# A change to a kernel

A Trainium2 kernel in Tile. Each change is traced through the code before it is run; then its result is given, and at the end why.

## The inputs

From the reference program:

~~~python
D_MODEL = 1024
BATCH = 1
SEQ = 512
DEPTH = 1
CTX_LEN = 256
GRID_W = 64
CHUNK = 64
EPS = 1e-6
GLA_HEADS = 4
GLA_DK = 64
GLA_DV = 128
GLA_INNER = GLA_HEADS * GLA_DV
GLA_RANK = 16
GLA_GATE_NORM = 16.0
SSD_HEADS = 8
SSD_P = 64
SSD_N = 64
SSD_GROUPS = 2
SSD_INNER = SSD_HEADS * SSD_P
SSD_CONV_DIM = SSD_INNER + 2 * SSD_GROUPS * SSD_N
CONV_K = 3
D_MIX = GLA_INNER + SSD_INNER
D_FF = -(-8 * D_MODEL // (3 * 256)) * 256
PROJ_SIZES = (GLA_HEADS * GLA_DK, GLA_HEADS * GLA_DK, GLA_INNER, GLA_INNER, 2 * GLA_RANK,
              SSD_INNER, SSD_CONV_DIM, 2 * SSD_HEADS)
D_IN_PROJ = sum(PROJ_SIZES)
PROJ_SPLITS = tuple(int(s) for s in np.cumsum(PROJ_SIZES)[:-1])
DEPTH_2 = 2
N_BRANCH = 4
BRANCH_WIDTH = 256
HEAD_DIM = 64
N_HEADS = BRANCH_WIDTH // HEAD_DIM
MLA_Q_RANK = 256
MLA_KV_RANK = 128
MLA_NOPE_DIM = 64
MLA_ROPE_DIM = 32
MLA_V_DIM = BRANCH_WIDTH // N_HEADS
ROPE_BASE = 10000.0
CONV_CH = BRANCH_WIDTH
CONV_WIDTH = 31
FORGET_BIAS_INIT = 3.0
TOP_K = 2
def setup_inputs(seed=0):
    out = dict(first_inputs(seed))
    for name, value in second_inputs(seed + 1).items():
        if name != "x":
            out[name + "_2"] = value
    return out
def setup_inputs(seed=0):
    import zlib
    import numpy as np
    out = dict(_drawn_inputs(seed))
    spreads = {}
    factors = {'conv_b': 4.02,
     'gla_bg_f': 2.769,
     'gla_bg_b': 2.969,
     'b_gate_2': 8.0,
     'b_forget_2': 56.232,
     'mla_q_norm_2': 8.0,
     'mla_kv_norm_2': 8.0,
     'conv_b_2': 6.546,
     'conv_ln_g_2': 7.291,
     'conv_ln_b_2': 8.0,
     'b_router_group_2': 4.623,
     'b_router_expert_2': 6.121}
    for name, (base, spread) in spreads.items():
        noise = np.random.default_rng([zlib.crc32(name.encode()), seed]).standard_normal(out[name].shape)
        drawn = base * np.exp(spread * noise) if base else spread * noise
        out[name] = jnp.asarray(drawn.astype(out[name].dtype))
    for name, factor in factors.items():
        out[name] = (out[name] * factor).astype(out[name].dtype)
    return out
~~~

## The kernel

This version passes the check below. Parts that the changes do not touch are left out, as marked.

~~~python
from contextlib import ExitStack
import numpy as np
import concourse.bass as bass
import concourse.tile as tile
from concourse import mybir
F32 = mybir.dt.float32
F32R = mybir.dt.float32r
BF = mybir.dt.bfloat16
I32 = mybir.dt.int32
AF = mybir.ActivationFunctionType
OP = mybir.AluOpType
AX = mybir.AxisListType.X
PSUM = bass.MemoryType.PSUM
DRAM = bass.MemoryType.DRAM
D = 1024
T = 512
TC = 256
TA = T + TC
# ... lines 19 to 24 left out
class Cols:
    def __init__(self):
        self.at = {}
        self.parts = []
        self.n = 0
    def add(self, name, a):
        a = np.ascontiguousarray(a)
        self.at[name] = self.n
        self.parts.append(a)
# ... lines 34 to 41 left out
def pack(i):
    i = {k: np.asarray(v) for k, v in i.items()}
    a = {}
    a["x"] = i["x"].reshape(T, D)
    a["ctx"] = i["ctx"].reshape(TC, D)
# ... lines 47 to 51 left out
    lrdt = np.concatenate([lr, dt], axis=2)
    units = [xbc[:, :, 0:256], xbc[:, :, 256:512], xbc[:, :, 512:768], lrdt, k, v[:, :, :256], v[:, :, 256:], q,
# ... lines 54 to 68 left out
    V = C1
    V.add("bmod", per_part(i["b_mod"][0]))
    V.add("nmix", per_part(i["norm_mix_pre"][0]))
    V.add("nffn", per_part(i["norm_ffn_pre"][0]))
# ... lines 73 to 79 left out
    V = C2
    for l in range(2):
# ... lines 82 to 110 left out
        V.add(f"cg{l}", per_part(g("conv_ln_g")))
# ... lines 112 to 117 left out
    for n, c in enumerate((C0, C1, C2)):
        a[f"cst{n}"] = np.ascontiguousarray(np.concatenate(c.parts, axis=1))
    R = Cols()
# ... lines 121 to 123 left out
    R.add("nmixp", i["norm_mix_post"][0])
    R.add("nffnp", i["norm_ffn_post"][0])
# ... lines 126 to 130 left out
    a["rows"] = np.concatenate(R.parts)
    return a, (C0, C1, C2), R
def consts():
# ... lines 134 to 137 left out
    C0.add("ident", (r == c).astype(f))
# ... lines 139 to 160 left out
class K:
    def __init__(self, tc, aps, out, C, R, dbg=None):
        self.tc, self.nc, self.i, self.out = tc, tc.nc, aps, out
        self.R, self.C, self.dbg = R, C, dbg
        self.ct = {}
        self.es = ExitStack()
        self.cst = self.es.enter_context(tc.tile_pool(name="cst", bufs=1))
        self.wraw = self.es.enter_context(tc.tile_pool(name="wraw", bufs=3))
        self.wsp = self.es.enter_context(tc.tile_pool(name="wsp", bufs=6))
        self.small = self.es.enter_context(tc.tile_pool(name="small", bufs=3))
        self.consts(0, self.cst)
    def dump(self, name, ap):
        if self.dbg is not None and name in self.dbg:
            self.nc.gpsimd.dma_start(self.dbg[name], ap)
# ... lines 175 to 177 left out
    def load(self, name, off, n):
        R = self.wraw.tile([128, 2048], F32, name="R")
        self.nc.sync.dma_start(R[:, :n], self.flat_ap(name, off, 128, n))
        return R
    def row(self, name, off, n, p=128):
        t = self.i["rows"]
# ... lines 184 to 194 left out
    def split(self, ap, n, lo=None):
        nc = self.nc
        H = self.wsp.tile([128, 512], F32R, name="H")
        L = self.wsp.tile([128, 512], F32R, name="L")
        nc.scalar.copy(H[:, :n], ap)
        (lo or nc.vector).tensor_sub(L[:, :n], ap, H[:, :n])
        return H, L
    def mm3(self, out, aH, aL, bH, bL, first, last):
        mm = self.nc.tensor.matmul
        mm(out, aH, bH, start=first, stop=False)
        mm(out, aH, bL, start=False, stop=False)
        mm(out, aL, bH, start=False, stop=last)
    def halves(self, R, kt, w, lo=None):
# ... lines 208 to 210 left out
        for k0 in range(0, kt, hk):
            k1 = min(kt, k0 + hk)
            H, L = self.split(R[:, k0 * w:k1 * w], (k1 - k0) * w, lo and lo[k0 // hk])
            Hv, Lv = (t[:, :(k1 - k0) * w].rearrange("p (k w) -> p k w", w=w) for t in (H, L))
            res += [(Hv[:, k - k0], Lv[:, k - k0]) for k in range(k0, k1)]
        return res
    def o1(self, R, kt, w, cts, toks, alloc, evac, lo=None):
        self.o1_s(self.halves(R, kt, w, lo), kt, cts, toks, alloc, evac)
    def o1_s(self, ks, kt, cts, toks, alloc, evac):
        for ci, (c0, m) in enumerate(cts):
            ps = alloc(ci)
            for k in range(kt):
                H, L = ks[k]
                for (xH, xL), t0, n, o in toks[ci] if isinstance(toks, dict) else toks:
                    self.mm3(ps[:m, o:o + n], H[:, c0:c0 + m], L[:, c0:c0 + m],
                             xH[:, k, t0:t0 + n], xL[:, k, t0:t0 + n], k == 0, k == kt - 1)
            evac(ci, ps)
    def o2a(self, R, kt, w, tts, alloc, evac, lo=None):
        self.o2a_s(self.halves(R, kt, w, lo), kt, tts, alloc, evac, 0, w)
    def o2a_s(self, ks, kt, tts, alloc, evac, c0, n):
        for (xH, xL), t, to in tts:
            ps = alloc(to)
            s = slice(t * 128, t * 128 + 128)
            for k in range(kt):
                H, L = ks[k]
                self.mm3(ps[:, :n], xH[:, k, s], xL[:, k, s], H[:, c0:c0 + n], L[:, c0:c0 + n], k == 0, k == kt - 1)
            evac(to, ps)
    def o2b(self, name, off, kts, xH, xL, kbase, alloc, evac):
        ps = [alloc(tt) for tt in range(4)]
        nk = sum(kts)
        k = 0
        for n in kts:
            R = self.load(name, off, n * 512)
            off += 128 * n * 512
            for H, L in self.halves(R, n, 512):
                for tt in range(4):
                    s = slice(tt * 128, tt * 128 + 128)
                    self.mm3(ps[tt], xH[:, kbase + k, s], xL[:, kbase + k, s], H, L, k == 0, k == nk - 1)
                k += 1
        for tt in range(4):
            evac(tt, ps[tt])
        return off
    def rsqrt(self, y, v, n):
        nc = self.nc
        t = self.small.tile([128, 64], F32, name="rs_t")[:, :n]
        nc.vector.tensor_scalar(y.bitcast(I32), v.bitcast(I32), -0.5, 1597463007.0, op0=OP.mult, op1=OP.add)
        for _ in range(3):
            nc.vector.tensor_mul(t, y, y)
# ... lines 259 to 266 stand in the diff
        p = self.bank()
        Rv = R.rearrange("p (k w) -> p k w", w=256)
# ... lines 269 to 284 stand in the diff
                                 start=True, stop=True)
        u0, n = us[0], len(us)
        b = k.vec("bmod", 2 * u0, 2 * n)[:, :, None].to_broadcast([128, 2 * n, 2])
        nc.vector.tensor_tensor(k.mT[:, 2 * u0:2 * u0 + 2 * n], p[:, :4 * n].rearrange("p (a b) -> p a b", b=2), b, op=OP.add)
    def scale(self, c0, gain, name):
        k = self.k
        s = k.c1p.tile([128, 8, 2], F32, name=name)
# ... lines 292 to 301 stand in the diff
            p = self.bank()
            nc.tensor.matmul(p[:, :256], k.con("selb"), row, start=True, stop=True)
            s = slice(256 * n, 256 * n + 256)
            nc.vector.tensor_tensor(M[:, s], p[:, :256], nb[:, 0], op=OP.add)
            nc.gpsimd.tensor_mul(M[:, s], M[:, s], nb[:, 1])
def block1_start(k):
    tc, nc = k.tc, k.nc
    V, A, G = nc.vector, nc.scalar, nc.gpsimd
# ... lines 310 to 315 left out
    with ExitStack() as es:
        P = lambda name, bufs, **kw: es.enter_context(tc.tile_pool(name=name, bufs=bufs, reuse_waits="tile", **kw))
        pp = P("pp", 2, space=PSUM)
        ps = P("ps", 2, space=PSUM)
        mp, m1 = P("mod", 2), P("mod1", 1)
# ... lines 321 to 326 left out
        xin = [m1.tile([128, D], F32, name=f"xin{t}") for t in range(6)]
        junk = m1.tile([128, D], F32, name="junk")
        ss = m1.tile([128, 6], F32, name="ss")
        rst = m1.tile([128, 6], F32, name="rst")
        def tokens(n):
# ... lines 332 to 335 left out
                A.activation(junk, xin[t], AF.Square, accum_out=ss[:, t:t + 1])
            if ts:
                c = slice(ts[0], ts[1] + 1)
                V.tensor_scalar(ss[:, c], ss[:, c], 1.0 / D, 1e-6, op0=OP.mult, op1=OP.add)
# ... lines 340 to 346 stand in the diff
        for kt in range(8):
            p = pp.tile([128, TA], F32, name="bk2", bufs=3)
            for t in range(6):
                nc.tensor.transpose(p[:, t * 128:t * 128 + 128], xin[t][:, kt * 128:kt * 128 + 128], k.con("ident"))
            h = mp.tile([128, TA], F32, name="h", bufs=3)
            for c, s in enumerate((slice(0, T), slice(T, TA))):
                sc, sh = a1[:, kt, c:c + 1], k.mT[:, kt, c:c + 1]
                if kt % 2:
                    A.activation(h[:, s], p[:, s], AF.Identity, scale=sc, bias=sh)
                else:
                    V.tensor_scalar(h[:, s], p[:, s], sc, sh, op0=OP.mult, op1=OP.add)
            for H, L, s in ((hH, hL, slice(0, T)), (cH, cL, slice(T, TA))):
                A.copy(H[:, kt], h[:, s])
                (G if kt in (1, 4, 6) else V).tensor_sub(L[:, kt], h[:, s], H[:, kt])
    return (hH, hL), (cH, cL)
def block1_mixer(k, hl, hc):
    tc, nc = k.tc, k.nc
    V, A, G = nc.vector, nc.scalar, nc.gpsimd
    mm = nc.tensor.matmul
    i = k.i
# ... lines 367 to 372 stand in the diff
        off = 0
        def nxt(n):
            nonlocal off
            R = k.load("win", off, 8 * n)
            off += 128 * 8 * n
            return R
        xs_tok = one.tile([128, 6, 512], F32, name="xs_tok")
# ... lines 380 to 390 stand in the diff
        dtt, av, cumd, ncm, ecum, etot, wst = (sm(n) for n in ("dtt", "av", "cumd", "ncm", "ecum", "etot", "wst"))
        rw = one.tile([128, 40], F32, name="rw")
        G.dma_start(rw[:, 0:16], k.row("alog", 0, 16))
        G.dma_start(rw[:, 16:32], k.row("dtb", 0, 16))
        G.dma_start(rw[:, 32:40], k.row("dskip", 0, 8))
        V.tensor_scalar(mup, k.con("mnf"), 0.0, None, op0=OP.is_lt)
# ... lines 397 to 403 stand in the diff
            ep = P2("ep", 1)
            wg = ep.tile([32, 512], F32, name="wg")
            G.dma_start(wg, i["wg"])
            rmask = ep.tile([128, TA], F32, name="rmask")
            G.memset(rmask, 1.0)
            G.memset(rmask[:, 0:TA:128], 0.0)
            def conv_ev(ft, p):
# ... lines 411 to 415 left out
                A.copy(xp[:, 1:9, 1:65], p[:, :T].rearrange("p (a b) -> p a b", b=64))
                if ctxp:
                    G.memset(xc[:, 0:258:257], 0.0)
                    A.copy(xc[:, 1:257], p[:, T:])
                acc = t3()
                al = acc[:, :T].rearrange("p (a b) -> p a b", b=64)
                E = V
                w = lambda t: k.vec("convw", 6 * t + ft)
                for t in range(9):
                    src = xp[:, t // 3:t // 3 + 8, t % 3:t % 3 + 64]
                    if t == 0:
                        E.tensor_scalar(al, src, w(t), k.vec("convb", ft), op0=OP.mult, op1=OP.add)
                    else:
                        E.scalar_tensor_tensor(al, src, w(t), al, op0=OP.mult, op1=OP.add)
                if ctxp:
                    for t in range(3):
                        src = xc[:, t:t + 256]
                        if t == 0:
                            E.tensor_scalar(acc[:, T:], src, w(3 + t), k.vec("convb", ft), op0=OP.mult, op1=OP.add)
                        else:
                            E.scalar_tensor_tensor(acc[:, T:], src, w(3 + t), acc[:, T:], op0=OP.mult, op1=OP.add)
# ... lines 437 to 468 stand in the diff
                    w = wg[:, 256 * d + 128 * ft:256 * d + 128 * ft + 128]
                    mm(p[:, :T], w, lrdt[0:32, :T], start=True, stop=True)
                    mm(p[:, T:], w, lrdt[0:32, T:], start=True, stop=True)
                    bg = k.vec("bgb" if d else "bgf", ft)
                    a, m = t3(), t3()
                    A.activation(a, p, AF.Abs, bias=bg)
                    A.activation(a, a, AF.Exp, scale=-1.0)
# ... lines 476 to 478 left out
                    c = cum[:, ft, d]
# ... lines 480 to 483 left out
                    cv = c.rearrange("p (c t) -> p c t", t=128)
                    vi = viol[:, 16 * ft + 8 * d:16 * ft + 8 * d + 8].rearrange("p (a b) -> p a b", b=2)
                    V.tensor_tensor(vi, cv[:, 0:4, 0:128:127], cv[:, 0:4, 64:65].to_broadcast([128, 4, 2]), op=OP.subtract)
# ... lines 487 to 492 stand in the diff
            pv = p[:, :288].rearrange("p (c n) -> p c n", n=48)
            bc = lambda ap: ap[:, None, :].to_broadcast([128, 6, 16])
            tm = t3()
# ... lines 496 to 498 left out
            A.activation(de, de, AF.Exp, scale=-1.0)
# ... lines 500 to 509 left out
            na = one.tile([128, 16], F32, name="na")
            A.activation(na, rw[:, 0:16], AF.Exp)
            V.scalar_tensor_tensor(av, dtt, -1.0, bc(na), op0=OP.mult, op1=OP.mult)
            q = bank()
            mm(q[:, 0:48], k.con("trif"), av[:, :, 0:8], start=True, stop=True)
            mm(q[:, 48:96], k.con("trib"), av[:, :, 8:16], start=True, stop=True)
            mm(q[:, 96:192], k.con("ones"), av.rearrange("p c n -> p (c n)"), start=True, stop=True)
# ... lines 517 to 527 left out
            k.dump("dtt", dtt)
            k.dump("cumd", cumd)
            rt = k.xtp.tile([128, 4, 512], F32, name="rt", tag="cH")
            zt = k.xtp.tile([128, 4, 512], F32, name="zt", tag="cL")
            for u in range(4):
                o = rt if u < 2 else zt
                s = slice(256 * (u % 2), 256 * (u % 2) + 256)
                k.o2a(nxt(256), 8, 256, tts[:4], bank,
# ... lines 536 to 541 stand in the diff
        qe = ar1[:, 2048:4096].rearrange("p (f d c t) -> p f d c t", f=2, d=2, c=4)
        two = P("two", 1)
        sgp = one.tile([128, 2, 8, 256], F32, name="sgp")
        ssp = ar2[:, 0:3072].rearrange("p (n e) -> p n e", n=6)
        G.memset(sgp, 0.0)
        G.memset(ar2[:, 0:3072], 0.0)
        et = one.tile([128, 2, 2, 6], F32, name="et")
        def gla_up(S, new, ft, c, ket, e):
            p = rb()
            mm(p[:, :256], ket, vt[:, c, 256 * ft:256 * ft + 256], start=True, stop=True)
# ... lines 552 to 557 left out
        for ft in range(2):
            q = qT[:, ft].rearrange("p (c t) -> p c t", t=128)
            kk = kT[:, ft].rearrange("p (c t) -> p c t", t=128)
            qf, kf = [None] * 2, [None] * 2
            for d in range(2):
                cv = cum[:, ft, d].rearrange("p (c t) -> p c t", t=128)
                e0 = 127 if d == 0 else 0
                arg = t3p.tile([128, 4, 128], F32, name="t3")
                V.tensor_tensor(arg, cv[:, 0:4], cv[:, 0:4, 64:65].to_broadcast([128, 4, 128]), op=OP.subtract)
                V.tensor_scalar(arg, arg, 480.0, -480.0, op0=OP.min, op1=OP.max)
                qf[d] = two.tile([128, 4, 128], F32, name=f"qf{d}", bufs=1)
                kf[d] = two.tile([128, 4, 128], F32, name=f"kf{d}", bufs=1)
                A.activation(qf[d], arg, AF.Exp, scale=1.0 / 16)
                A.activation(kf[d], arg, AF.Exp, scale=-1.0 / 16)
                V.tensor_mul(qf[d], qf[d], q)
                V.tensor_mul(kf[d], kf[d], kk[:, 0:4])
                A.activation(qe[:, ft, d], cv[:, 0:4], AF.Exp, scale=1.0 / 16)
                G.tensor_mul(qe[:, ft, d], qe[:, ft, d], q)
                A.activation(et[:, ft, d], cv[:, :, e0], AF.Exp, scale=1.0 / 16)
                ke = t3p.tile([128, 6, 128], F32, name="t3")
                V.tensor_tensor(ke, cv, cv[:, :, e0:e0 + 1].to_broadcast([128, 6, 128]), op=OP.subtract)
                A.activation(ke, ke, AF.Exp, scale=-1.0 / 16)
                G.tensor_mul(ke, ke, kk)
                kt = two.tile([128, 5, 128], F32, name="ket")
                l0 = d
                p1, p2 = rb(), rb()
                for n in range(3):
                    nc.tensor.transpose(p1[:, n * 128:n * 128 + 128], ke[:, l0 + n], ident)
                for n in range(2):
                    nc.tensor.transpose(p2[:, n * 128:n * 128 + 128], ke[:, 4 + n], ident)
                A.copy(kt[:, 0:3], p1[:, :384].rearrange("p (c t) -> p c t", t=128))
                A.copy(kt[:, 3:5], p2[:, :256].rearrange("p (c t) -> p c t", t=128))
# ... lines 590 to 599 left out
            for hh in range(2):
                s = slice(64 * hh, 64 * hh + 64)
                pd = [rb(), rb()]
                for d in range(2):
                    for c in range(4):
                        mm(pd[d][:, c * 128:c * 128 + 128], kf[d][s, c], qf[d][s, c], start=True, stop=True)
                pv = [x.rearrange("p (c t) -> p c t", t=128) for x in pd]
                o = att[:, ft, hh]
# ... lines 608 to 613 stand in the diff
        V.reduce_sum(fl, pv[0:1, :32], axis=AX)
        fi = one.tile([1, 1], I32, name="fi")
        V.tensor_copy(fi, fl)
        rv = nc.values_load(fi[0:1, 0:1], min_val=0, max_val=8192)
        with tc.If(rv > 0):
            with tc.For_i(0, 128, 1) as it:
                ci = one.tile([128, 2, 2, 4], F32, name="ci")
                qi = one.tile([128, 2, 4], F32, name="qi")
                mi = one.tile([128, 2], F32, name="mi")
                dy1 = bass.ds(it, 1)
                for ft in range(2):
                    V.tensor_copy(ci[:, ft], cum[:, ft, :, :T].rearrange("p d (c t) -> p d c t", t=128)[:, :, :, dy1]
                                  .rearrange("p d c o -> p d (c o)"))
                    V.tensor_copy(qi[:, ft], qT[:, ft].rearrange("p (c t) -> p c t", t=128)[:, :, dy1]
# ... lines 628 to 630 left out
                for ft in range(2):
                    for c in range(4):
                        pg = rb()
                        qs = two.tile([128, 2], F32, name="qs")
                        V.tensor_scalar(qs, k.con("hm", 2), qi[:, ft, c:c + 1], None, op0=OP.mult)
                        for d in range(2):
                            e = t3p.tile([128, 128], F32, name="t3")
                            V.tensor_scalar(e, cum[:, ft, d, c * 128:c * 128 + 128], ci[:, ft, d, c:c + 1], 0.0,
                                            op0=OP.subtract, op1=OP.max)
                            A.activation(e, e, AF.Exp, scale=-1.0 / 16)
                            V.tensor_mul(e, e, kT[:, ft, c * 128:c * 128 + 128])
                            mm(pg[:, 2 * d:2 * d + 2], e, qs, start=True, stop=True)
                        t1 = two.tile([128, 2], F32, name="gt1")
                        V.tensor_scalar(t1, pg[:, 0:2], mi[:, 0:1], None, op0=OP.mult)
# ... lines 645 to 650 stand in the diff
                            wst[:, c, 8 * d:8 * d + 8][:, :, None].to_broadcast([128, 8, 64]), op=OP.mult)
            p = rb()
            mm(p, b_tok[:, c], xw.rearrange("p h e -> p (h e)"), start=True, stop=True)
            if S is not None:
                G.tensor_tensor(new.rearrange("p (h e) -> p h e", e=64), S.rearrange("p (h e) -> p h e", e=64),
                                etot[:, c, 8 * d:8 * d + 8][:, :, None].to_broadcast([128, 8, 64]), op=OP.mult)
# ... lines 657 to 668 left out
        k.dump("Ss", ssp[:, 1])
        ys = one.tile([128, 4, 6], F32, name="ys")
        junk = one.tile([128, 256], F32, name="jk")
        for c in range(4):
            cur, nx = (c + 1) % 2, c % 2
            cs = slice(c * 128, c * 128 + 128)
            py = ps.tile([128, 512], F32, name="py")
            for ft in range(2):
                o = py[:, 256 * ft:256 * ft + 256]
                mm(o, qe[:, ft, 0, c], sgp[:, ft, c], start=True, stop=False)
                mm(o, qe[:, ft, 1, c], sgp[:, ft, 4 + c], start=False, stop=False)
                for hh in range(2):
                    h = 2 * ft + hh
                    mm(o[:, 128 * hh:128 * hh + 128], att[:, ft, hh, c], vt[:, c, 128 * h:128 * h + 128],
# ... lines 683 to 692 stand in the diff
                for d in range(2):
                    pr = rb()
                    for h in range(4):
                        n = 8 * d + 4 * g + h
                        mm(pr[:, 128 * h:128 * h + 128], av[:, c, n:n + 1].to_broadcast([128, 128]),
                           k.con("trib" if d else "trif"), start=True, stop=True)
                    e = two.tile([128, 4, 128], F32, name=f"qf{d}", bufs=1)
                    for h in range(4):
                        n = 8 * d + 4 * g + h
                        V.scalar_tensor_tensor(e[:, h], pr[:, 128 * h:128 * h + 128], ncm[:, c, n:n + 1],
                                               k.con("mnb" if d else "mnf"), op0=OP.subtract, op1=OP.add)
# ... lines 704 to 710 stand in the diff
            y = t3p.tile([128, 8, 64], F32, name="t3")
            t = t3p.tile([128, 8, 64], F32, name="t3")
            for d in range(2):
                pi = rb()
                mm(pi, cTt[:, cs], (ssp[:, cur] if d == 0 else ssp[:, 2 + c]), start=True, stop=True)
                eb = ecum[:, c, 8 * d:8 * d + 8][:, :, None].to_broadcast([128, 8, 64])
# ... lines 717 to 719 left out
            G.tensor_tensor(t, xs_tok[:, c].rearrange("p (h e) -> p h e", e=64),
                            rw[:, 32:40][:, :, None].to_broadcast([128, 8, 64]), op=OP.mult)
# ... lines 722 to 726 left out
            rs = two.tile([128, 6], F32, name="rsm")
# ... lines 728 to 731 left out
                o = rt[:, c, 128 * h:128 * h + 128]
                V.scalar_tensor_tensor(o, py[:, 128 * h:128 * h + 128], rs[:, h:h + 1], o, op0=OP.mult, op1=OP.mult)
            for g in range(2):
                V.tensor_scalar(zt[:, c, 256 * g:256 * g + 256], y2[:, 256 * g:256 * g + 256], rs[:, 4 + g:5 + g], None,
# ... lines 736 to 741 stand in the diff
        for kt in range(8):
            p = rb()
            src = rt if kt < 4 else zt
            c0 = 128 * (kt % 4)
            for t in range(4):
                nc.tensor.transpose(p[:, 128 * t:128 * t + 128], src[:, t, c0:c0 + 128], ident)
            g = k.vec("gnorm") if kt < 4 else k.vec("snorm", kt - 4)
            A.activation(oH[:, kt], p, AF.Copy, scale=g)
            V.scalar_tensor_tensor(oL[:, kt], p, g, oH[:, kt], op0=OP.mult, op1=OP.subtract)
    return oH, oL
def block1_tail(k, oH, oL):
# ... lines 753 to 770 stand in the diff
            def f(t, p):
                o = y[:, t, 512 * half:512 * half + 512]
                if first:
                    A.copy(o, p)
# ... lines 775 to 779 left out
        def residual(M):
            ss = two.tile([128, 4], F32, name="ss")
            rs = two.tile([128, 4], F32, name="rs")
            V.tensor_tensor(ss, sq[:, :, 0], sq[:, :, 1], op=OP.add)
            V.tensor_scalar(ss, ss, 1.0 / D, 1e-6, op0=OP.mult, op1=OP.add)
            k.rsqrt(rs, ss, 4)
            for t in range(4):
                V.scalar_tensor_tensor(y[:, t], y[:, t], rs[:, t:t + 1], M, op0=OP.mult, op1=OP.mult)
                V.tensor_add(xr[:, t], xr[:, t], y[:, t])
# ... lines 789 to 798 stand in the diff
        sx = one.tile([128, 4, 2], F32, name="sx")
        for t in range(4):
            for h in range(2):
                A.activation(junk, xr[:, t, 512 * h:512 * h + 512], AF.Square, accum_out=sx[:, t, h:h + 1])
        V.tensor_tensor(ss, sx[:, :, 0], sx[:, :, 1], op=OP.add)
        V.tensor_scalar(ss, ss, 1.0 / D, 1e-6, op0=OP.mult, op1=OP.add)
# ... lines 805 to 807 left out
        xa = k.xtp.tile([128, 2, D], F32, name="xa", tag="cH")
        xb = k.xtp.tile([128, 2, D], F32, name="xb", tag="cL")
        xn = [xa[:, 0], xa[:, 1], xb[:, 0], xb[:, 1]]
        for t in range(4):
            G.tensor_scalar(xn[t], xr[:, t], rs[:, t:t + 1], None, op0=OP.mult)
        for kt in range(8):
            p = bank()
            for t in range(4):
                nc.tensor.transpose(p[:, 128 * t:128 * t + 128], xn[t][:, 128 * kt:128 * kt + 128], ident)
            h = two.tile([128, T], F32, name="h")
            V.tensor_scalar(h, p, k.a4[:, kt, 0:1], k.mT[:, 24 + kt, 0:1], op0=OP.mult, op1=OP.add)
            A.copy(fH[:, kt], h)
            V.tensor_sub(fL[:, kt], h, fH[:, kt])
        off = 0
        for s in range(2):
            uH = one.tile([128, 11, T], F32R, name="uH")
            uL = one.tile([128, 11, T], F32R, name="uL")
            for f in range(11):
                R = k.load("wff", (11 * s + f) * 128 * 2048, 2048)
                got = {}
                def ev(ci, p, f=f, got=got):
                    if ci == 0:
                        g = two.tile([128, T], F32, name="sg")
                        A.activation(g, p, AF.Silu)
                        got["g"] = g
                    else:
                        h = two.tile([128, T], F32, name="hh")
                        V.tensor_tensor(h, got["g"], p, op=OP.mult)
                        A.copy(uH[:, f], h)
                        G.tensor_sub(uL[:, f], h, uH[:, f])
# ... lines 838 to 846 stand in the diff
        self.k, self.g, self.b, self.np = k, g, b, np
        self.st = {}
    def half(self, t, h):
        k = self.k
        if t not in self.st:
            self.st[t] = k.small.tile([128, 2, 6], F32, name="bst", bufs=4)
        k.nc.vector.bn_stats(self.st[t][:, h], k.xr[:, t, 512 * h:512 * h + 512])
    def finish(self, t):
        k, nc = self.k, self.k.nc
        V, A, G = nc.vector, nc.scalar, nc.gpsimd
        small = lambda name, n=1: k.small.tile([128, n], F32, name=name, bufs=4)
        mv, v, r, n = small("bmv", 2), small("lnv"), small("lnr"), small("lnn")
        V.bn_aggr(mv, self.st.pop(t))
# ... lines 860 to 862 left out
        for h in range(2):
            x = k.xr[:, t, 512 * h:512 * h + 512]
            A.activation(x, x, AF.Identity, bias=n, scale=r)
            E = G if h and t < self.np else V
            E.tensor_mul(x, x, self.g[h])
            E.tensor_add(x, x, self.b[h])
def rope_tables(k):
    nc = k.nc
    V, A, G = nc.vector, nc.scalar, nc.gpsimd
    cos = k.c2.tile([128, T], F32, name="cos")
    sin = k.c2.tile([128, T], F32, name="sin")
    with k.tc.tile_pool(name="rope", bufs=1, reuse_waits="tile") as p:
        zero = p.tile([128, 512], F32, name="zero")
        G.memset(zero, 0.0)
        for yd in k.yd:
            for n in range(2):
                G.dma_start(yd[T * n:T * n + T].rearrange("(p a) (b d) -> p (a b) d", p=128, d=512),
                            zero[:, None, :].to_broadcast([128, 8, 512]))
# ... lines 881 to 888 left out
        V.tensor_scalar(n, n, 12582912.0, None, op0=OP.subtract)
# ... lines 890 to 900 left out
        V.tensor_scalar(n, a, float(np.pi), None, op0=OP.is_gt)
# ... lines 902 to 905 left out
def transposed_split(k, bank, xH, xL):
    nc = k.nc
    for t in range(4):
        for h in range(2):
            p = bank()
            for c in range(4):
                nc.tensor.transpose(p[:, 128 * c:128 * c + 128], k.xr[:, t, 512 * h + 128 * c:512 * h + 128 * c + 128],
                                    k.con("ident"))
            pv = p.rearrange("p (c t) -> p c t", c=4)
            o = slice(4 * h, 4 * h + 4), slice(128 * t, 128 * t + 128)
            nc.scalar.copy(xH[:, o[0], o[1]], pv)
            nc.vector.tensor_sub(xL[:, o[0], o[1]], pv, xH[:, o[0], o[1]])
def layer_mix(k, l):
    tc, nc = k.tc, k.nc
    V, A, G = nc.vector, nc.scalar, nc.gpsimd
    mm = nc.tensor.matmul
    i, xr = k.i, k.xr
    ident = k.con("ident")
    with ExitStack() as es:
        P = lambda name, bufs, **kw: es.enter_context(tc.tile_pool(name=name, bufs=bufs, reuse_waits="tile", **kw))
        es_a = ExitStack()
        pa = P("pa", 1, space=PSUM)
        bank = lambda *_: pa.tile([128, 512], F32, name="bk", bufs=3)
        pbank = lambda *_: pa.tile([128, 512], F32, name="pj")
        abank = lambda *_: pa.tile([128, 512], F32, name="sc", bufs=2)
        tbank = lambda *_: pa.tile([128, 512], F32, name="pt")
        obank = lambda *_: pa.tile([128, 512], F32, name="ov")
# ... lines 933 to 935 left out
        xtp, s1 = P("xt2", 1, side="right"), P("s1", 1)
# ... lines 937 to 939 left out
        acc, sq = ma[:, 0:2], ma[:, 2:4]
        transposed_split(k, bank, xH, xL)
        x = (xH, xL)
        lat = [(x, 0, T, 0)]
        tts = [(x, t, t) for t in range(4)]
        cts = [(0, 128), (128, 128)]
        off = 0
        def nxt(n):
            nonlocal off
            R = k.load(f"win{l}", off, 8 * n)
            off += 128 * 8 * n
            return R
# ... lines 952 to 958 left out
        V.tensor_copy(idb, ident)
# ... lines 960 to 965 left out
        pA = es_a.enter_context(tc.tile_pool(name="pA", bufs=1, reuse_waits="tile"))
# ... lines 967 to 971 left out
        def cqev(c, n):
            def f(t, p):
                A.copy(ctk[t][:, 256 * c:256 * c + n], p[:, :n])
                A.activation(junk[:, :n], ctk[t][:, 256 * c:256 * c + n], AF.Square, accum_out=css[:, t, c:c + 1])
            return f
        k.o2a(nxt(256), 8, 256, tts, bank, cqev(0, 256), (G, G, G, G))
        G.memset(hp[:, :, 0:30], 0.0)
        for f in range(2):
            got = {}
            def cev(ci, p, f=f, got=got):
                if ci == 0:
                    got["a"] = p
                else:
                    t = mb[:, f]
                    A.activation(t, p, AF.Tanh, scale=0.5)
                    V.scalar_tensor_tensor(hp[:, f, 30:542], t, 1.0, got["a"], op0=OP.add, op1=OP.mult)
            k.o1(nxt(256), 8, 256, cts, lat, bank, cev)
        taps = [(f, t) for t in range(31) for f in range(2)]
        def conv(n):
            while taps and n:
                n -= 1
                f, t = taps.pop(0)
                src, w = hp[:, f, t:t + 512], cw[:, 2 * t + f:2 * t + f + 1]
                if t == 0:
                    V.tensor_scalar(acc[:, f], src, w, k.vec(f"cb{l}", f), op0=OP.mult, op1=OP.add)
                else:
                    V.scalar_tensor_tensor(acc[:, f], src, w, acc[:, f], op0=OP.mult, op1=OP.add)
        R = nxt(196)
        ks = k.halves(R, 8, 196)
        k.o2a_s(ks, 8, tts, bank, cqev(1, 128), 0, 128)
        k.o1_s(ks, 8, [(128, 68)], lat, bank, lambda ci, p: A.copy(krf[:68], p[:68]))
# ... lines 1003 to 1008 left out
        for c in range(3):
            p = tbank()
            for t in range(4):
                nc.tensor.transpose(p[:, 128 * t:128 * t + 128], ctk[t][:, 128 * c:128 * c + 128], ident)
            g = k.vec(f"cn{l}", c)
            A.activation(cH[:, c], p, AF.Copy, scale=g)
            V.scalar_tensor_tensor(cL[:, c], p, g, cH[:, c], op0=OP.mult, op1=OP.subtract)
        def qkv(v):
# ... lines 1017 to 1019 left out
            k.o1(nxt(256), 8, 256, cts, lat, bank, lambda ci, p: A.activation(q[:, ci], p, AF.Copy, scale=0.125))
            conv(10)
            k.o1(nxt(256), 8, 256, cts, lat, bank, lambda ci, p: A.copy(kk[:, ci], p))
            conv(10)
            k.o2a(nxt(256), 8, 256, tts, bank, lambda t, p: A.copy(v[:, t], p[:, :256]))
# ... lines 1025 to 1029 left out
        fa, fm, one = mb[:, 2], mb[:, 3], mb[:, 1]
        bfc = k.vec(f"bf{l}")[fr]
        A.activation(fa[fr], krf[fr], AF.Abs, bias=bfc)
        A.activation(fa[fr], fa[fr], AF.Exp, scale=-1.0)
        A.activation(fa[fr], fa[fr], AF.Ln, bias=1.0)
        V.tensor_scalar(fm[fr], krf[fr], bfc, 0.0, op0=OP.add, op1=OP.min)
        V.tensor_sub(fa[fr], fa[fr], fm[fr])
        G.memset(one[fr], 1.0)
        V.tensor_tensor_scan(fx[fr], one[fr], fa[fr], 0.0, op0=OP.mult, op1=OP.add)
        V.tensor_copy(fx[0:4], fx[fr])
        R = k.load(f"mla{l}", 0, 1536)
# ... lines 1041 to 1048 left out
        def uqev(ci, p):
            if ci < 4:
                A.copy(qh[ci // 2][0:64, ci % 2], p[0:64])
            elif ci == 4:
# ... lines 1053 to 1056 left out
        k.o1_s(uq, 2, [(64 * h, 64) for h in range(4)] + [(256, 128), (384, 128)], cq, bank, uqev)
# ... lines 1058 to 1067 left out
        k.o1_s(uk, 1, [(64 * h, 64) for h in range(4)], [(ckv, 0, T, 0)], bank,
               lambda ci, p: A.copy(kh[ci // 2][0:64, ci % 2], p[0:64]))
        k.o2a_s(uk, 1, [(ckv, t, t) for t in range(4)], bank, lambda t, p: A.copy(mv[:, t], p[:, :256]), 256, 256)
        conv(62)
        es_a.close()
        pB = P("pB", 1)
        et = lambda: pB.tile([128, 512], F32, name="e", bufs=2)
        ut = lambda: pB.tile([128, 512], F32, name="u", bufs=2)
        ptt = lambda: pB.tile([128, 512], F32, name="ptt", bufs=3)
        tgt = lambda: pB.tile([128, 512], F32, name="tg", bufs=8)
        pm = pbank()
        for f in range(2):
            mm(pm, k.con("ones"), acc[:, f], start=f == 0, stop=f == 1)
        for f in range(2):
            V.scalar_tensor_tensor(acc[:, f], pm, -1.0 / 256, acc[:, f], op0=OP.mult, op1=OP.add)
# ... lines 1083 to 1103 left out
        def gates(n):
# ... lines 1105 to 1112 left out
            for d in range(4):
                R = k.load(f"wgt{l}", (4 * b + d) * 128 * 2048, 2048)
                k.o1(R, 8, 256, cts, lat, bank, gev(d))
            return tg
        def branch(n, tg, yH, yL):
# ... lines 1118 to 1127 left out
            for h in range(2):
                R = k.load(f"wbr{l}", (2 * b + h) * 128 * 1024, 1024)
# ... lines 1130 to 1216 left out
        for c in range(4):
            R = k.load(f"wo{l}", c * 128 * 2048, 2048)
            k.o2a(R, 8, 256, [((mH, mL), t, t) for t in range(4)], bank, oev(c))
        k.dump(f"xm{l}", xr)
def layer_moe(k, l):
    tc, nc = k.tc, k.nc
    V, A, G = nc.vector, nc.scalar, nc.gpsimd
    mm = nc.tensor.matmul
    i, xr = k.i, k.xr
    ident = k.con("ident")
    xd, yd = k.xd[l], k.yd[l]
    units = 0
    def raw(src):
# ... lines 1230 to 1232 left out
        R = k.big([2048]) if n < 8 else k.wraw.tile([128, 2048], F32, name="R")
        nc.sync.dma_start(R, src)
        return R
    with ExitStack() as es:
        P = lambda name, bufs, **kw: es.enter_context(tc.tile_pool(name=name, bufs=bufs, reuse_waits="tile", **kw))
        s1 = P("m1", 1)
        pp = P("mps", 1, space=PSUM)
# ... lines 1240 to 1248 left out
        L = k.wsp.tile([128, 512], F32, name="lg", tag="L")[:, :144].rearrange("p (t n) -> p t n", n=36)
# ... lines 1250 to 1283 left out
        M = [rt([4, 32], "M0"), rt([4, 32], "M1")]
# ... lines 1285 to 1320 left out
        for j in range(2):
            R = k.wsp.tile([128, 4, 128], F32, name="Rx", tag="H")
# ... lines 1323 to 1356 left out
        V.tensor_scalar(tid, tid, 1.0, None, op0=OP.add)
# ... lines 1358 to 1362 left out
        V.reduce_sum(gp, gn, axis=AX)
        V.tensor_scalar(m1, m2, 1.0, None, op0=OP.add)
# ... lines 1365 to 1377 left out
        def tables():
            places()
            q = hb()
            for n in range(8):
                j, t = n // 4, n % 4
                R = k.wsp.tile([128, 128], F32, name="Rt", tag="L")
# ... lines 1384 to 1401 left out
        def at(ap):
            E = mybir.EngineType
# ... lines 1404 to 1418 left out
            s = ep.tile([128, 256], F32, name="es")
# ... lines 1420 to 1528 left out
def body(tc, aps, out, C, R, dbg=None):
    k = K(tc, aps, out, C, R, dbg)
    nc = k.nc
    with k.es:
# ... lines 1533 to 1535 left out
        if aps.get("x1") is None:
            with tc.tile_pool(name="xtp", bufs=1) as k.xtp, tc.tile_pool(name="c1", bufs=1) as k.c1p:
# ... lines 1538 to 1541 left out
        else:
            k.xr = k.es.enter_context(tc.tile_pool(name="xrp", bufs=1, side="right", reuse_waits="tile")).tile([128, 4, D], F32, name="xr")
            nc.sync.dma_start(k.xr, aps["x1"].rearrange("(t p) d -> p t d", p=128))
        k.c2 = k.es.enter_context(tc.tile_pool(name="c2", bufs=1, reuse_waits="tile"))
# ... lines 1546 to 1551 left out
        bp = k.es.enter_context(tc.tile_pool(name="big", bufs=8, reuse_waits="tile"))
# ... lines 1553 to 1556 left out
def kernel(**inputs):
# ... lines 1558 to 1562 left out
    for name, a in arrays.items():
        dram[f"in_{name}_dram"] = a
        aps[name] = nc.dram_tensor(f"in_{name}_dram", a.shape, mybir.dt.from_np(a.dtype), kind="ExternalInput").ap()
# ... lines 1566 to 1570 left out
~~~

## The check

Each version is built for the chip and then run in the instruction-level simulator with its race detector on. The run must end, and the outputs must be finite and agree with the reference within bounds. A version can fail by a data race, a semaphore race, a deadlock, NaN or inf, wrong values, a read of memory that it has not written, or a refusal by the build. The simulator fills memory that was never written with NaN and refuses most reads of bytes that still belong to an earlier tile. Tile gives a tile its slot at its first write; tiles of one tag take their slots in the order in which the code first writes them, while other ready work may be reordered; a deadlock over slots is found when the kernel is built.

## Change 1, to the kernel above

~~~diff
--- before.py
+++ after.py
@@ -259,8 +259,8 @@
             nc.vector.scalar_tensor_tensor(t, t, -0.5, v, op0=OP.mult, op1=OP.mult)
             nc.vector.scalar_tensor_tensor(y, t, 1.5, y, op0=OP.add, op1=OP.mult)
 class Mod:
-    def __init__(self, k, pool, bank):
-        self.k, self.mp, self.bank = k, pool, bank
+    def __init__(self, k, bank):
+        self.k, self.bank = k, bank
     def unit(self, u):
         k, nc = self.k, self.k.nc
         R = k.load("wmod", u * 128 * 2048, 2048)
@@ -269,16 +269,17 @@
         for kt in range(8):
             g = kt % 4
             nc.tensor.matmul(p[32 * g:32 * g + 32, :256], k.SC[:, kt, :], Rv[:, kt, :], start=kt < 4, stop=kt >= 4)
-        row = self.mp.tile([128, 256], F32, name="row", bufs=5)
-        nc.vector.tensor_copy(row, p[:, :256])
+        row = k.wsp.tile([128, 512], F32, name="row", tag="H")[:, :256]
+        nc.scalar.copy(row, p[:, :256])
         return row
     def cols(self, us, between=None):
         k, nc = self.k, self.k.nc
-        p, rows = self.bank(), []
+        rows = []
         for n, u in enumerate(us):
             rows.append(self.unit(u))
             if between:
                 between(n)
+        p = self.bank()
         for n, row in enumerate(rows):
             for j in range(2):
                 nc.tensor.matmul(p[:, 4 * n + 2 * j:4 * n + 2 * j + 2], row[:, 128 * j:128 * j + 128], k.con("sel", 2),
@@ -292,10 +293,11 @@
         g = k.vec(gain, 0, 8)[:, :, None].to_broadcast([128, 8, 2])
         k.nc.vector.scalar_tensor_tensor(s, k.mT[:, c0:c0 + 8], 1.0, g, op0=OP.add, op1=OP.mult)
         return s
-    def rowvec(self, us, post, M):
+    def rowvec(self, u0, post, M, n0):
         k, nc = self.k, self.k.nc
-        for n, u in enumerate(us):
-            nb = self.mp.tile([128, 2, 256], F32, name="nb")
+        for n in range(n0, n0 + 2):
+            u = u0 + n
+            nb = k.wsp.tile([128, 2, 256], F32, name="nb", tag="L")
             nc.gpsimd.dma_start(nb[:, 0], k.row("bmod", 256 * u, 256))
             nc.gpsimd.dma_start(nb[:, 1], k.row(post, 256 * n, 256))
             row = self.unit(u)
@@ -340,7 +342,7 @@
                 k.rsqrt(rst[:, c], ss[:, c], 2)
                 A.activation(xin[ts[0]], xin[ts[0]], AF.Copy, scale=rst[:, ts[0]:ts[0] + 1])
                 V.tensor_scalar(xin[ts[1]], xin[ts[1]], rst[:, ts[1]:ts[1] + 1], None, op0=OP.mult)
-        md = Mod(k, mp, lambda: ps.tile([128, 512], F32, name="bk"))
+        md = Mod(k, lambda: ps.tile([128, 512], F32, name="bk"))
         md.cols(list(range(4, 8)), tokens)
         a1 = md.scale(8, "nmix", "a1")
         md.cols(list(range(0, 4)))
@@ -367,6 +369,8 @@
     ident = k.con("ident")
     with ExitStack() as es:
         P = lambda name, bufs, **kw: es.enter_context(tc.tile_pool(name=name, bufs=bufs, reuse_waits="tile", **kw))
+        es_g = ExitStack()
+        gl = es_g.enter_context(tc.tile_pool(name="gl", bufs=1, side="right", reuse_waits="tile"))
         one = P("one", 1)
         t3p = P("t3", 4)
         t3 = lambda: t3p.tile([128, TA], F32, name="t3")
@@ -380,11 +384,11 @@
         b_tok = one.tile([128, 6, 128], F32, name="b_tok")
         bT = one.tile([128, TA], F32, name="bT")
         cTt = one.tile([128, T], F32, name="cTt")
-        lrdt = one.tile([48, TA], F32, name="lrdt")
-        kT = one.tile([128, 2, TA], F32, name="kT")
+        lrdt = gl.tile([48, TA], F32, name="lrdt")
+        kT = gl.tile([128, 2, TA], F32, name="kT")
         vt = one.tile([128, 6, 512], F32, name="vtok")
-        qT = one.tile([128, 2, T], F32, name="qT")
-        cum = one.tile([128, 2, 2, TA], F32, name="cum")
+        qT = gl.tile([128, 2, T], F32, name="qT")
+        cum = gl.tile([128, 2, 2, TA], F32, name="cum")
         viol = one.tile([128, 32], F32, name="viol")
         mup = one.tile([128, 128], I32, name="mup")
         sm = lambda name, n=16: one.tile([128, 6, n], F32, name=name)
@@ -397,7 +401,7 @@
         with ExitStack() as e2:
             P2 = lambda name, bufs, **kw: e2.enter_context(tc.tile_pool(name=name, bufs=bufs, reuse_waits="tile", **kw))
             pp = P2("pp", 2, space=PSUM)
-            ps = P2("ps", 4, space=PSUM)
+            ps = P2("ps", 2, space=PSUM)
             bank = lambda *_: ps.tile([128, 512], F32, name="bk")
             bank2 = lambda *_: pp.tile([128, TA], F32, name="bk2")
             cvp = P2("cv", 2)
@@ -437,32 +441,33 @@
                 if ft == 5:
                     A.activation(cTt, acc[:, :T], AF.Silu)
                     return
-                o = bT if ft == 4 else t3()
+                o = bT if ft == 4 else acc
                 A.activation(o, acc, AF.Silu)
-                q = bank2()
-                for t in range(6):
-                    nc.tensor.transpose(q[:, t * 128:t * 128 + 128], o[:, t * 128:t * 128 + 128], ident)
-                qv = q.rearrange("p (t c) -> p t c", c=128)
-                if ft == 4:
-                    A.copy(b_tok, qv)
-                else:
-                    A.copy(xs_tok[:, :, ft * 128:ft * 128 + 128], qv)
+                pend.append((ft, o))
+            def turn(n):
+                for _ in range(n):
+                    ft, o = pend.pop(0)
+                    q = pp.tile([128, TA], F32, name="tq", bufs=1)
+                    for t in range(6):
+                        nc.tensor.transpose(q[:, t * 128:t * 128 + 128], o[:, t * 128:t * 128 + 128], ident)
+                    A.copy(b_tok if ft == 4 else xs_tok[:, :, ft * 128:ft * 128 + 128], q.rearrange("p (t c) -> p t c", c=128))
+            pend = []
             cts = [(0, 128), (128, 128)]
             lat = (hl, 0, T, 0)
             both = [lat, (hc, 0, TC, T)]
             for u in range(3):
                 k.o1(nxt(256), 8, 256, cts, both if u < 2 else {0: both, 1: [lat]}, bank2,
                      lambda ci, p, u=u: conv_ev(2 * u + ci, p))
+                if u:
+                    turn(2)
+            k.o1(nxt(48), 8, 48, [(0, 48)], both, bank2, lambda ci, p: A.copy(lrdt, p[:48]))
+            k.o1(nxt(256), 8, 256, cts, both, bank2, lambda ci, p: A.copy(kT[:, ci], p))
+            turn(1)
             k.dump("xs_tok", xs_tok)
             k.dump("bT", bT)
-            k.o1(nxt(48), 8, 48, [(0, 48)], both, bank2, lambda ci, p: A.copy(lrdt, p[:48]))
-            k.o1(nxt(256), 8, 256, cts, both, bank2, lambda ci, p: A.copy(kT[:, ci], p))
             tts = [(hl, t, t) for t in range(4)] + [(hc, t, 4 + t) for t in range(2)]
             for u in range(2):
                 k.o2a(nxt(256), 8, 256, tts, bank, lambda t, p, u=u: A.copy(vt[:, t, 256 * u:256 * u + 256], p[:, :256]))
-            k.o1(nxt(256), 8, 256, cts, [lat], bank, lambda ci, p: A.activation(qT[:, ci], p, AF.Copy, scale=0.125))
-            k.dump("kT", kT)
-            k.dump("vt", vt)
             for ft in range(2):
                 for d in range(2):
                     p = bank2()
@@ -487,6 +492,9 @@
                     V.tensor_mul(vi, vi, vi)
                     V.tensor_scalar(vi, vi, 480.0 * 480.0, None, op0=OP.is_gt)
             k.dump("cum0", cum[:, 0])
+            k.o1(nxt(256), 8, 256, cts, [lat], bank, lambda ci, p: A.activation(qT[:, ci], p, AF.Copy, scale=0.125))
+            k.dump("kT", kT)
+            k.dump("vt", vt)
             p = bank()
             for c in range(6):
                 nc.tensor.transpose(p[:, 48 * c:48 * c + 48], lrdt[:, c * 128:c * 128 + 128], ident[:48, :48])
@@ -536,6 +544,7 @@
                       lambda t, p, o=o, s=s: A.activation(o[:, t, s], p[:, :256], AF.Silu))
         ps = P("ps", 1, space=PSUM)
         rb = lambda: ps.tile([128, 512], F32, name="rb", bufs=4)
+        md = Mod(k, lambda: ps.tile([128, 512], F32, name="md"))
         ar1 = k.xtp.tile([128, 4096], F32, name="ar1", tag="xH")
         ar2 = k.xtp.tile([128, 4096], F32, name="ar2", tag="xL")
         att = ar1[:, 0:2048].rearrange("p (f h c t) -> p f h c t", f=2, h=2, c=4)
@@ -608,6 +617,9 @@
                 V.tensor_tensor(o, pv[0], k.con("mgl")[:, None, :].to_broadcast([128, 4, 128]), op=OP.mult)
                 V.copy_predicated(o, mup[:, None, :].to_broadcast([128, 4, 128]), pv[1])
         k.dump("Sg", sgp[:, 0, 0])
+        md.cols(list(range(12, 16)))
+        md.cols(list(range(16, 20)))
+        k.a4 = md.scale(32, "nffn", "a4")
         pv = rb()
         mm(pv[0:1, :32], k.con("ones", 1), viol, start=True, stop=True)
         fl = one.tile([1, 1], F32, name="fl")
@@ -645,6 +657,13 @@
                         V.scalar_tensor_tensor(att[:, ft, :, c, dy1].rearrange("p h o -> p (h o)"),
                                                pg[:, 2:4], mi[:, 1:2], t1, op0=OP.mult, op1=OP.add)
         k.dump("att", att)
+        es_g.close()
+        k.xr = k.es.enter_context(tc.tile_pool(name="xrp", bufs=1, side="right", reuse_waits="tile")).tile([128, 4, D], F32, name="xr")
+        nc.sync.dma_start(k.xr, i["x"].rearrange("(t p) d -> p t d", p=128))
+        k.mpool = ExitStack()
+        mp = k.mpool.enter_context(tc.tile_pool(name="mvec", bufs=1, side="right", reuse_waits="tile"))
+        k.M2 = mp.tile([128, D], F32, name="M2")
+        k.M5 = mp.tile([128, D], F32, name="M5")
         def ssd_up(S, new, d, c):
             xw = two.tile([128, 8, 64], F32, name="xw")
             G.tensor_tensor(xw, xs_tok[:, c].rearrange("p (h e) -> p h e", e=64),
@@ -683,10 +702,12 @@
                        start=False, stop=hh == 1)
             for h in range(4):
                 A.activation(junk[:, :128], py[:, 128 * h:128 * h + 128], AF.Square, accum_out=ys[:, c, h:h + 1])
-            pcg = [ps.tile([128, 128], F32, name=f"pcg{g}") for g in range(2)]
+            cg = two.tile([128, 2, 128], F32, name="cg", bufs=1)
             for g in range(2):
                 r = slice(64 * g, 64 * g + 64)
-                mm(pcg[g], bT[r, cs], cTt[r, cs], start=True, stop=True)
+                pcg = rb()
+                mm(pcg[:, :128], bT[r, cs], cTt[r, cs], start=True, stop=True)
+                A.copy(cg[:, g], pcg[:, :128])
             psy = ps.tile([128, 512], F32, name="psy")
             for g in range(2):
                 E = []
@@ -704,7 +725,7 @@
                     A.activation(e, e, AF.Exp)
                     E.append(e)
                 G.tensor_add(E[0], E[0], E[1])
-                V.tensor_tensor(E[0], E[0], pcg[g][:, None, :].to_broadcast([128, 4, 128]), op=OP.mult)
+                V.tensor_tensor(E[0], E[0], cg[:, g:g + 1, :].to_broadcast([128, 4, 128]), op=OP.mult)
                 for h in range(4):
                     hd = 4 * g + h
                     mm(psy[:, 64 * hd:64 * hd + 64], E[0][:, h], xs_tok[:, c, 64 * hd:64 * hd + 64], start=True, stop=True)
@@ -736,6 +757,8 @@
                                 op0=OP.mult)
             if c < 3:
                 ssd_up(ssp[:, cur], ssp[:, nx], 0, c)
+            u0, post, M = (8, "nmixp", k.M2) if c < 2 else (20, "nffnp", k.M5)
+            md.rowvec(u0, post, M, 2 * (c % 2))
         k.dump("o", rt)
         oH = k.xtp.tile([128, 8, T], F32R, name="xH")
         oL = k.xtp.tile([128, 8, T], F32R, name="xL")
@@ -753,18 +776,15 @@
     tc, nc = k.tc, k.nc
     V, A, G = nc.vector, nc.scalar, nc.gpsimd
     i = k.i
-    xr = k.xr = k.es.enter_context(tc.tile_pool(name="xrp", bufs=1, side="right", reuse_waits="tile")).tile([128, 4, D], F32, name="xr")
+    xr = k.xr
     with ExitStack() as es:
+        es.enter_context(k.mpool)
         P = lambda name, bufs, **kw: es.enter_context(tc.tile_pool(name=name, bufs=bufs, reuse_waits="tile", **kw))
         ps = P("ps", 8, space=PSUM)
         one, two = P("one", 1), P("two", 2)
         bank = lambda *_: ps.tile([128, 512], F32, name="bk")
         ident = k.con("ident")
         junk = one.tile([128, 512], F32, name="junk")
-        nc.gpsimd.dma_start(xr, i["x"].rearrange("(t p) d -> p t d", p=128))
-        md = Mod(k, two, bank)
-        M2 = one.tile([128, D], F32, name="M2", tag="M")
-        md.rowvec([8, 9, 10, 11], "nmixp", M2)
         y = one.tile([128, 4, D], F32, name="y")
         sq = one.tile([128, 4, 2], F32, name="sq")
         def evac(half, first=True, last=True):
@@ -789,10 +809,7 @@
         off = 0
         for h in range(2):
             off = k.o2b("wout", off, (4, 4), oH, oL, 0, bank, evac(h))
-        md.cols(list(range(12, 16)))
-        md.cols(list(range(16, 20)))
-        k.a4 = md.scale(32, "nffn", "a4")
-        residual(M2)
+        residual(k.M2)
         k.dump("x1", xr)
         ss = one.tile([128, 4], F32, name="ssf")
         rs = one.tile([128, 4], F32, name="rsf")
@@ -838,9 +855,7 @@
                 k.o1(R, 8, 256, [(0, 128), (128, 128)], [((fH, fL), 0, T, 0)], bank, ev)
             for h in range(2):
                 off = k.o2b("wdn", off, (4, 4, 3), uH, uL, 0, bank, evac(h, s == 0, s == 1))
-        M5 = one.tile([128, D], F32, name="M5", tag="M")
-        md.rowvec([20, 21, 22, 23], "nffnp", M5)
-        residual(M5)
+        residual(k.M5)
         k.dump("xb1", xr)
 class LN:
     def __init__(self, k, g, b, np):
~~~

### Trace

1. Hunks in order.
- `Mod.__init__`: pool argument dropped.
- `unit`/`cols`: `row` moves to `wsp` tag H (6 slots), copied by ScalarE; `p = self.bank()` follows the units.
- `rowvec`: two units per call; `nb` moves to tag L.
- `block1_start`: constructor call.
- Mixer: right-side pool `gl` takes `lrdt`, `kT`, `qT`, `cum`.
- Projection pool `ps`: 4 to 2 banks.
- `conv_ev`: Silu in place on `acc`; transposes deferred to `turn`, PSUM tag `tq`.
- `qT` projection moves behind the gate loop.
- Second `Mod` with PSUM tag `md`, one slot.
- `cols(12..19)` and `a4` move before the `If`.
- `gl` closes; `xr`, `M2`, `M5` open on the right.
- `pcg` becomes `rb` plus an SBUF copy `cg`.
- `rowvec` enters the `c` loop.
- Tail: matching removals; `mvec` closes at its end.

2. PSUM, projection phase. `bk2` is 768 fp32 = 3072 bytes, 2 banks, times 2 slots = 4. `tq` with `bufs=1` takes 2, `bk` 2. The total is 8, the bank count in the Trainium skill, "PSUM — Partial Sum Buffer". Does any code hold three `bk` tiles? `o2a` and the `qT` projection hold one each; the dt part holds `p` and `q`. Lines 496 to 527 are partly left out; the printed ones need two. Each `tq` transpose writes 128 columns at `t * 128`: t=0..3 in the first bank, t=4,5 in the second, none across the edge.

3. PSUM, second phase. Before: `rb` 4, `py`, `pcg0`, `pcg1`, `psy` = 8. After: `rb` 4, `md`, `py`, `psy` = 7.

4. Do the deferred transposes exhaust `t3` (4 slots)?
- u=0: `acc` of ft 0 and 1 are pending, 2 held.
- u=1: ft 2 and 3 join, 4 held; `turn(2)` reads ft 0 and 1 and needs only `tq`, leaving 2.
- u=2: ft 4 takes a slot, freed after `A.activation(o, acc, AF.Silu)` into `bT`; ft 5 takes one, freed after the `cTt` write. Peak 4. `turn(2)` pops ft 2 and 3.
- `turn(1)` pops ft 4, whose source is `bT`.
Five pushes (ft 5 returns early) meet five pops. Each `tq` tile is released by its `A.copy`, which waits on nothing later. Lines 411 to 415, which allocate `xp` and `xc`, are left out. On the printed lines the count never reaches 5, and `pend` is empty before the gate loop's `a, m = t3(), t3()`.

5. Values of that hunk. `pend` is bound before the first `conv_ev` call. `xs_tok` columns 0 to 511 come from ft 0..3 and `b_tok` from ft 4, all long before the SSD part reads them. The in-place Silu has identical input and output patterns, element onto the same element.

6. Weight offsets. `nxt` order before: 256 ×3, 48, k, v, v, q. After: the same, because the printed gate loop makes no `nxt` call and q still precedes the `rt`/`zt` units. `qT` is first read at `q = qT[:, ft]`, after its moved writer.

7. Can one `md` slot deadlock `cols`? Unit n writes `p`, `nc.scalar.copy(row, p[:, :256])` releases it, unit n+1 takes the slot. The final `p = self.bank()` is first written after the fourth copy; the old order would have held the slot through the units. Four `row` tiles are live at once in 6 H slots, and earlier H tiles are released by earlier matmuls. The copy reads 128 partitions × 256 columns: kt=0..3 start quadrants 0..3, kt=4..7 accumulate there, so all are written. ScalarE may read PSUM. In `block1_start` the same path has 2 banks.

8. `rowvec` by hand: c=0 gives u0=8, n=0,1 (units 8, 9); c=1 gives n0=2 (10, 11); c=2 gives u0=20, n=0,1 into `M5`; c=3 gives 22, 23. Row offset `256 * n` and slice `256 * n` cover 0 to 1023 of each vector, as the former enumeration did. Per unit `md` is taken twice in sequence with the `row` copy between. `nb` is 2 × 256 × 4 = 2048 bytes, equal to an L slot; both halves are written by DMA before `tensor_tensor` and `tensor_mul` read them. The GpSimd multiply touches SBUF only.

9. Moved `cols`. Units 12..15 write `mT[:, 24:32]`, read in the tail as `k.mT[:, 24 + kt]`; units 16..19 write `mT[:, 32:40]`, read by `scale(32, ...)` directly after. `a4` is in `k.c1p`, opened in `body` around this block. The allocation of `k.SC` and `k.mT` is left out; the old tail read both after the mixer, so their lifetime spans the new position. The work sits outside the `If` and runs on either branch.

10. Is a `gl` tile used after `es_g.close()`? `cum`, `kT`, `qT` are last read inside the `For_i`, `lrdt` at the dt transposes. The `c` loop reads `qe`, `att`, `sgp`, `vt`, `bT`, `cTt`, `av`, `ncm`, `ecum`, none of them in `gl`. Lines 657 to 668 are left out. The `xr` load reuses those bytes, and Tile gives the slot at this first write, after the release of the former tiles. The sync queue entries behind it are `wmod` loads for `rowvec`, which nothing before the `If` needs, so no cycle forms.

11. Pool order on the right: `gl` opens and closes, `xrp` opens, `mvec` opens and closes at the tail's end, `xrp` stays on `k.es`. This is last in, first out.

12. SBUF per partition. `gl`: 3072 + 6144 + 4096 + 12288 = 25600 bytes, moved out of `one`. Its successors: 16384 + 4096 + 4096 = 24576, which is smaller. `cg` adds 1024 bytes to `two`. The tail gains 8192 and loses `M` 4096, `row` 5 × 1024 and `nb` 2 × 2048. The mixer total cannot be formed, since constants and several tiles are left out; growth is 1 KiB.

13. `pcg`. g=0 uses array rows 0..63, g=1 rows 64..127; the same skill page warns that different row tiles must not write one bank together. Each `pcg = rb()` is its own tile: either another bank, or the same slot after `A.copy(cg[:, g], pcg[:, :128])` has released it. `cg[:, g]` is written before its read. The multiply now has two SBUF inputs; the Trainium skill, "VectorE: DVE Perf Modes", requires them to start in the same quadrant, and `E[0]` and `cg` both start at partition 0.

14. Removed tail lines. The `xr` load, `M2`, `M5` and `a4` each have a new writer earlier in program order, and `residual(k.M2)` reads `xr` through the same tile. `M2` and `M5` now have separate buffers, so no shared slot wait is lost.

15. Weighing. No printed line yields a slot cycle, an unwritten read or a changed value. The riskiest new access is the `xr` load over bytes that the conditional loop reads through `gl`; `es_g.close()` placed after the `If` closes it. The remaining doubt is the 1 KiB growth in a mixer whose total is unknown, which would show as a refusal by the build. The forecast is a pass.

Verdict before the run: it passes the check (chance of passing: 75 in 100).

### Result

The version passed the check.

## Why change 1 passed

A near version failed with a data race:

~~~text
PsumBankConflict: PSUM bank conflict (core 0): PE WRITE(pcg_2748) and the earlier PE WRITE(pcg_2748) both use PSUM bank 6, partitions 0-31, and nothing orders them: the earlier instruction is PE instruction #1317 and engine PE is only synchronized with PE instructions through #1279. PSUM collision: two Tensor Engine matmuls from different row tiles (stationary operands at SBUF partitions 0 and 64, tiling mode 64x128) write the same PSUM bank quadrant (partitions 0-127 and 0-127) without ordering. The PE array runs different row tiles of one tiling mode concurrently; on trn2 this is NRT error 1004 (PSUM_COLLISION) at 4 or more fp32 columns per matmul and silently wrong sums at 1-2 columns.
[cut]
~~~

From that version to this one:

~~~diff
--- before.py
+++ after.py
@@ -703,8 +703,10 @@
             for h in range(4):
                 A.activation(junk[:, :128], py[:, 128 * h:128 * h + 128], AF.Square, accum_out=ys[:, c, h:h + 1])
-            pcg = ps.tile([128, 2, 128], F32, name="pcg")
+            cg = two.tile([128, 2, 128], F32, name="cg", bufs=1)
             for g in range(2):
                 r = slice(64 * g, 64 * g + 64)
-                mm(pcg[:, g], bT[r, cs], cTt[r, cs], start=True, stop=True)
+                pcg = rb()
+                mm(pcg[:, :128], bT[r, cs], cTt[r, cs], start=True, stop=True)
+                A.copy(cg[:, g], pcg[:, :128])
             psy = ps.tile([128, 512], F32, name="psy")
             for g in range(2):
@@ -724,5 +726,5 @@
                     E.append(e)
                 G.tensor_add(E[0], E[0], E[1])
-                V.tensor_tensor(E[0], E[0], pcg[:, g:g + 1, :].to_broadcast([128, 4, 128]), op=OP.mult)
+                V.tensor_tensor(E[0], E[0], cg[:, g:g + 1, :].to_broadcast([128, 4, 128]), op=OP.mult)
                 for h in range(4):
                     hd = 4 * g + h
~~~

The change holds at the pair of `pcg` matmuls in the `c` loop. `r = slice(64 * g, 64 * g + 64)` puts the stationary operand `bT[r, cs]` at partition 0 for g=0 and at partition 64 for g=1, so the two matmuls run on different row tiles. The deciding rule stands in the Trainium skill, "PSUM — Partial Sum Buffer": different row tiles may not access one bank at the same time, and software must order them. The message states the same rule.

The kernel before the change was protected by two tiles, `name=f"pcg{g}"`, a bank each. The near version packed both into `ps.tile([128, 2, 128], F32, name="pcg")`: 2 × 128 × 4 = 1024 bytes, inside one 2 KiB bank. Both `mm(pcg[:, g], ...)` write all 128 partitions back to back, with disjoint columns and no wait. That is the message: two writes of `pcg_2748` in bank 6, stationary operands at partitions 0 and 64.

Here `pcg = rb()` stands inside the `g` loop, so each matmul gets its own tile: another bank, or a slot released only after `A.copy(cg[:, g], pcg[:, :128])`, which waits for the first matmul. The later multiply reads `cg` from SBUF. Behaviour on a chip: not run.

The trace in hindsight. Step 13 decided it: it named the row-tile rule and closed it with `pcg = rb()` and the `A.copy` release. One clause of step 7 is false: the old order would not have held the slot through the units, because Tile gives a tile its slot at its first write, and in the old order `p` is also first written after the units. The step's conclusion, that one `md` slot does not deadlock `cols`, stands. The recount confirms 4 + 2 + 2 = 8 banks, 4 + 3 = 7 banks, 25600 against 24576 bytes, five pushes and five pops, and a `t3` peak of 4.

Steps 2, 4, 9, 10 and 12 rested on left-out lines; the pass settles them for the check: `bk` with 2 slots, `t3` with 4, the lifetime of `k.SC` and `k.mT`, the reuse of `gl` bytes, and the SBUF fit. Step 15 ranked the `xr` load riskiest; the near run failed at `pcg` instead.

To carry over. When a change frees PSUM banks by merging or re-tagging tiles, check every pair of matmuls of one tiling mode whose stationary operands start at different partitions (here 0 and 64) and that would write the same PSUM bank quadrant: each needs its own PSUM tile, or a wait or an explicit drain between them, since disjoint columns of one bank do not separate them.
